# A change to a kernel

A Trainium2 kernel in raw Bass for eight cores. Each change is traced through the code before it is run; then its result is given, and at the end why.

## The inputs

From the reference program:

~~~python
D_MODEL = 1024
BATCH = 8
SEQ = 8192
DEPTH = 1
EPS = 1e-6
D_FF = 2816
A_WIDTH = 1024
A_GROUPS = 8
A_GROUP_DIM = A_WIDTH // A_GROUPS
A_CHUNK = 128
B_HEADS = 4
B_KEY_DIM = D_MODEL // 2
B_VAL_DIM = D_MODEL
B_HEAD_K = B_KEY_DIM // B_HEADS
B_HEAD_V = B_VAL_DIM // B_HEADS
B_GATE_RANK = 16
B_GATE_TAU = 16.0
B_CHUNK = 64
IN_SIZES = (A_WIDTH, A_WIDTH,
            B_KEY_DIM, B_KEY_DIM,
            B_VAL_DIM, B_VAL_DIM,
            B_GATE_RANK,
            2 * D_MODEL)
D_IN = sum(IN_SIZES)
kernel_name = "hybrid_gmlp_gla_macaron_block"
def setup_inputs(seed: int = 0) -> dict:
    key = jax.random.key(seed)
    ks = iter(jax.random.split(key, 32))
    L = DEPTH
    def w(shape, fan_in):
        return jax.random.normal(next(ks), shape, jnp.float32) * fan_in ** -0.5
    def gain(shape):
        return 1.0 + 0.1 * jax.random.normal(next(ks), shape, jnp.float32)
    def small(shape, scale):
        return scale * jax.random.normal(next(ks), shape, jnp.float32)
    return {
        "x": jax.random.normal(next(ks), (BATCH, SEQ, D_MODEL), jnp.float32),
        "ffn1_norm": gain((L, D_MODEL)),
        "ffn1_w_in": w((L, D_MODEL, 2 * D_FF), D_MODEL),
        "ffn1_w_out": w((L, D_FF, D_MODEL), D_FF),
        "mix_norm": gain((L, D_MODEL)),
        "w_in": w((L, D_MODEL, D_IN), D_MODEL),
        "b_gate": small((L, 2 * D_MODEL), 0.1),
        "a_ln_gain": gain((L, A_WIDTH)),
        "a_ln_bias": small((L, A_WIDTH), 0.02),
        "a_w_s": w((L, A_GROUPS, A_CHUNK, A_CHUNK), A_CHUNK),
        "a_b_s": gain((L, A_GROUPS, A_CHUNK)),
        "b_w_alpha": w((L, B_GATE_RANK, B_KEY_DIM), B_GATE_RANK),
        "b_b_alpha": small((L, B_KEY_DIM), 0.5),
        "b_head_norm": gain((L, B_HEADS, B_HEAD_V)),
        "w_proj_a": w((L, A_WIDTH, D_MODEL), A_WIDTH),
        "w_proj_b": w((L, B_VAL_DIM, D_MODEL), B_VAL_DIM),
        "w_o": w((L, D_MODEL, D_MODEL), D_MODEL),
        "ffn2_norm": gain((L, D_MODEL)),
        "ffn2_w_in": w((L, D_MODEL, 2 * D_FF), D_MODEL),
        "ffn2_w_out": w((L, D_FF, D_MODEL), D_FF),
        "final_norm": gain((D_MODEL,)),
    }
~~~

## The kernel

This version passes the check below. Parts that the changes do not touch are left out, as marked.

~~~python
import bisect
import numpy as np
from contextlib import ExitStack
import concourse.bass as bass
import concourse.mybir as mybir
from concourse.bass_utils import run_bass_kernel_spmd
F32 = mybir.dt.float32
BF16 = mybir.dt.bfloat16
AF = mybir.ActivationFunctionType
ALU = mybir.AluOpType
D = 1024
DFF = 2816
NF = DFF // 128
T = 512
# ... lines 15 to 19 left out
NRING = 5
# ... lines 21 to 31 left out
class Op:
    __slots__ = ("eng", "fn", "deps", "idx", "signal", "sigidx", "dma", "sem", "semval",
                 "cost", "lat", "tab", "dcost", "order", "start", "end", "alloc", "pts", "prio")
class Prog:
    ENGS = ("pe", "act", "dve", "pool", "sp")
    SEM_NS = 90
    AHEAD = {"pe": 200, "act": 30, "dve": 30, "pool": 30, "sp": 400}
# ... lines 39 to 44 left out
    def add(self, eng, fn, reads=(), writes=(), dma_sem=None, cost=100, lat=0, tab=None, dcost=0,
            alloc=(), after=(), prio=None):
        i = len(self.ops)
        deps = set(after)
        for k in reads:
            w = self.lw.get(k)
            if w is not None:
                deps.add(w)
        for k in writes:
            w = self.lw.get(k)
            if w is not None:
                deps.add(w)
            r = self.rd.get(k)
            if r:
                deps.update(r)
        for k in writes:
            self.lw[k] = i
            self.rd[k] = []
        for k in reads:
            if k in self.rd:
                self.rd[k].append(i)
            else:
                self.rd[k] = [i]
        deps.discard(i)
        op = Op()
        op.eng, op.fn, op.deps, op.idx = eng, fn, deps, i
        op.signal, op.sigidx = False, -1
        op.dma = dma_sem is not None
        op.sem, op.semval = dma_sem, 0
        op.cost, op.lat, op.tab, op.dcost = cost, lat, tab, dcost
        op.order = -1
        op.start = op.end = 0
        op.alloc = list(alloc)
        op.pts = {k for k in list(reads) + list(writes) if isinstance(k, PT)}
        op.prio = i if prio is None else prio
        for p in op.pts:
            p.ops.append(i)
            p.left += 1
        self.ops.append(op)
        return i
    def schedule(self):
        ops = self.ops
        n = len(ops)
        succ = [[] for _ in range(n)]
        left = [0] * n
        for op in ops:
            left[op.idx] = len(op.deps)
            for d in op.deps:
                succ[d].append(op.idx)
# ... lines 94 to 113 left out
        allocs = [h for h in heads if ops[h[1]].alloc]
# ... lines 115 to 118 left out
        while done < n:
# ... lines 120 to 127 left out
            for e in self.ENGS:
                if e in cache:
                    pick = cache[e]
                else:
# ... lines 132 to 136 left out
                    for pr, j in ready[e]:
                        if pr > cap and (e != "pool" or not ops[j].dma or pr > edge + self.DMA_AHEAD):
                            continue
                        s, banks = max(t, rt[j]), None
                        if e == "pe":
                            k = len(ops[j].alloc)
# ... lines 143 to 145 left out
                            if k:
                                s, banks = max(s, fb[k + spare - 1][0]), [b for _, b in fb[:k]]
# ... lines 148 to 160 left out
            for p, b in zip(op.alloc, banks or ()):
# ... lines 162 to 172 left out
            if op.dma:
# ... lines 174 to 179 left out
            order[e].append(op)
# ... lines 181 to 196 left out
    def finalize(self):
        ops = self.ops
        self.schedule()
        for e in self.ENGS:
            for op in self.order[e]:
                if op.dma:
# ... lines 203 to 205 left out
        for op in ops:
            keep = set()
            for d in op.deps:
# ... lines 209 to 211 left out
                keep.add(d)
# ... lines 213 to 217 left out
        seen = {e: {x: 0 for x in self.ENGS} for e in self.ENGS}
        clock = {}
        for op in self.seq:
            known = seen[op.eng]
            need = {}
            keep = set()
            for d in sorted(op.deps, key=lambda i: -pos[i]):
                o = ops[d]
                if o.dma:
                    keep.add(d)
# ... lines 228 to 232 left out
            for e, (v, d) in need.items():
                if any(clock[d2].get(e, 0) >= v for e2, (v2, d2) in need.items() if e2 != e):
                    continue
                keep.add(d)
# ... lines 237 to 241 left out
            for d in keep:
                if not ops[d].dma:
                    ops[d].signal = True
            c = dict(known)
            if not op.dma:
# ... lines 247 to 255 left out
    def emit(self, nc, es):
# ... lines 257 to 259 left out
        for e in self.ENGS:
            n = self.sig_cnt[e] // EPOCH + 1
            eng_sems[e] = [es.enter_context(nc.semaphore(f"e_{e}_{k}")) for k in range(n)]
        dma_sems = {name: es.enter_context(nc.semaphore(f"d_{name}")) for name in self.dma_cnt}
        block = es.enter_context(nc.Block())
        def run(engname, e):
            waited = {}
            table = None
            tail = {op.sem for op in self.order["sp"][-2:]}
# ... lines 269 to 273 left out
            for k, op in enumerate(self.order[engname]):
                if engname == "sp" and k == len(self.order["sp"]) - 2:
                    close([name for name in self.dma_cnt if name not in tail])
                need = {}
                for d in op.deps:
                    o = ops[d]
                    if o.dma:
# ... lines 281 to 299 left out
                if op.dma:
# ... lines 301 to 303 left out
            if engname == "sp":
                close(list(self.dma_cnt))
        @block.tensor
        def _(e):
            run("pe", e)
        @block.scalar
        def _(e):
            run("act", e)
        @block.vector
        def _(e):
            run("dve", e)
        @block.gpsimd
        def _(e):
            run("pool", e)
        @block.sync
        def _(e):
            run("sp", e)
# ... lines 321 to 325 left out
def build_nc(n_tok=SEQ):
    assert n_tok % T == 0
    n_pass = n_tok // T
# ... lines 329 to 331 left out
    def dram_in(name, shape):
        return nc.dram_tensor(name, list(shape), F32, kind="ExternalInput").ap()
    x_d = dram_in("x", (n_pass, 8, 128, T))
    w_src = {
        "f1i": dram_in("w_f1i", (11, 128, 4096)),
# ... lines 337 to 341 left out
    wst2_d = dram_in("w_f1s", (2, 4, 128, 1024))
    walr_d = dram_in("walr", (128, 256))
    cols_d = dram_in("cols", (128, 96))
# ... lines 345 to 348 left out
    y_d = nc.dram_tensor("y", [n_pass, 8, 128, T], F32, kind="ExternalOutput").ap()
    x2_d = nc.dram_tensor("s_x2", [8, 128, T], F32, kind="Internal").ap()
    w_scr = {k: nc.dram_tensor("s_" + k, list(v.shape[:-1]) + [v.shape[-1] + 64], BF16,
                               kind="Internal").ap()[:, :, 0:v.shape[-1]] for k, v in w_src.items()}
    def sb(name, shape, dt):
        return es.enter_context(nc.sbuf_tensor("sb_" + name, list(shape), dt))
    layout = [("x0", 16), ("x1", 16), ("h0", 8), ("h1", 8), ("B", 22), ("u", 8), ("mt", 8), ("vb", 8),
# ... lines 356 to 363 left out
    class Buf:
        def __init__(self, start, dt, chunk, shift=0):
            self.g, self.dt, self.n = at_g[start] + shift if isinstance(start, str) else start, dt, chunk
            self.size = chunk * (4 if dt is F32 else 2) // 1024
        def ap(self, c=0, k=1):
            if self.dt is F32:
                o = self.g * 256 + c * self.n
                return arena[:, o:o + k * self.n]
            o = self.g * 512 + c * self.n
            return arena_b[:, o:o + k * self.n]
        def key(self, c=0, k=1):
            a = self.g + c * self.size
            return [("A", i) for i in range(a, a + k * self.size)]
    X = [Buf("x0", F32, T), Buf("x1", F32, T), Buf("EE", F32, T)]
    H = [Buf("h0", BF16, T), Buf("h1", BF16, T), Buf("u", BF16, T, 44)]
    BB = [Buf("B", BF16, T), Buf("u", BF16, T), Buf("u", BF16, T, 22)]
    XR = Buf("u", F32, T, 44)
    WST = [Buf("u", F32, 1024, 22), Buf("EE", F32, 1024)]
    TMP = Buf("B", F32, T, 16)
    G = Buf("B", F32, 1024)
    Gh = Buf("B", F32, 512)
    U = Buf("u", BF16, T)
    MT = Buf("mt", BF16, T)
    V = Buf("vb", BF16, 512)
    OGT = Buf("og", BF16, T)
    EE = Buf("EE", F32, T)
    OG = Buf("EE", BF16, 1024)
    AT = Buf("at", F32, T)
    SQ = Buf("sq", F32, T)
    ACC = Buf("acc", F32, T)
    SQB = Buf("sqb", BF16, T)
    SQ0, SQ1 = Buf("u", BF16, T), Buf("u", F32, T, 8)
    ALR = Buf("alr", BF16, T)
    RS = [Buf("rstd", F32, T), Buf("tabA", F32, T), Buf("tabA", F32, T, 2)]
    RH = Buf("h1", F32, T, 6)
# ... lines 399 to 403 left out
    RING = [Buf(at_g["ring"] + 8 * i, BF16, 4096) for i in range(NRING)]
# ... lines 405 to 408 left out
    ones_b = sb("ones_b", (128, 128), BF16)
    smask = sb("smask", (128, T), F32)
    cols = sb("cols", (128, 96), F32)
# ... lines 412 to 414 left out
    CN_F1, CN_MX, CN_F2, CN_FIN, CN_BG, CN_HG = 0, 8, 16, 24, 32, 48
# ... lines 416 to 426 left out
    def pa(p, a=0, z=512):
        return ps[p.bank][:, a:z]
# ... lines 429 to 439 left out
    def pe(items, reads, writes, n=512, start=True, stop=True, alloc=(), after=()):
        items = [(o, list(pp)) for o, pp in items]
        k = sum(len(pp) for _, pp in items)
        def fn(e):
            ins = None
            for o, pp in items:
                m = len(pp)
                oa = o()
                for i, (l, r) in enumerate(pp):
                    ins = e.matmul(oa, l, r, start=start and i == 0, stop=stop and i == m - 1)
            return ins
        return P.add("pe", fn, reads, writes, cost=c_mm(n, k), lat=PE_LAT, alloc=alloc, after=after)
    def act(fn, reads, writes, n=512, k=1, tab=None, cost=None, after=()):
        return P.add("act", fn, reads, writes, cost=cost or c_act(n, k), lat=75, tab=tab, after=after)
    def dve(fn, reads, writes, n=512, k=1, fast=1, after=()):
        return P.add("dve", fn, reads, writes, cost=c_dve(n, k, fast), lat=90, after=after)
    def pool(fn, reads, writes, cost):
        return P.add("pool", fn, reads, writes, cost=cost, lat=60)
    DMA_PLAIN, DMA_CAST = 1 / 335.0, 1 / 280.0
    def dma(eng, out, in_, reads, writes, sem, nbytes, cast=False, after=()):
        return P.add(eng, lambda e: e.dma_start(out=out, in_=in_), reads, writes, dma_sem=sem,
                     cost=550 if eng == "pool" else 60, dcost=nbytes * (DMA_CAST if cast else DMA_PLAIN),
                     after=after)
    bg = []
    def step(n=1):
        for _ in range(min(n, len(bg))):
# ... lines 466 to 468 left out
    seen = set()
    casts = []
    def next_slot():
        slot = state["wcnt"] % NRING
        state["wcnt"] += 1
        return slot
    def stream(kind, j, after=(), dst=None, store=True):
        src, scr = w_src[kind][j], w_scr[kind][j]
        n = src.shape[-1]
        slot = next_slot() if dst is None else None
        buf, q = (RING[slot], f"{slot}") if dst is None else (dst, f"e{dst.g}")
        d = buf.ap()[:, 0:n]
        if (kind, j) not in seen:
            seen.add((kind, j))
            dma("pool", d, src, [], buf.key(), f"wc{q}", 128 * n * 4, cast=True, after=after)
            if store:
                dma("sp", scr, d, buf.key(), [("scr", kind, j)], f"ws{q}", 128 * n * 2)
        else:
            dma("sp", d, scr, [("scr", kind, j), ("scr", kind, j, 0)], buf.key(), f"w{q}", 128 * n * 2, after=after)
        return slot if dst is None else dst
    def stream_staged(kind, j, hook=None, at=1):
        slot = next_slot()
        loads = []
        del casts[:]
        seen.add((kind, j))
        for g in range(4):
            loads.append(dma("sp", WST[j].ap(g), wst2_d[j, g], [], WST[j].key(g),
                             f"wst{j}{g}", 524288))
            kk = Buf(RING[slot].g, BF16, 1024).key(g)
            casts.append(act(lambda e, g=g: e.copy(out=RING[slot].ap()[:, g * 1024:(g + 1) * 1024], in_=WST[j].ap(g)),
                             WST[j].key(g), kk, n=1024))
            if g == at and hook:
                hook()
        return slot, loads
    def store_w(slot, kind, j, after=()):
        dma("sp", w_scr[kind][j], RING[slot].ap(), RING[slot].key(), [("scr", kind, j)], f"ws{slot}", 1048576,
            after=after)
    def convert(name, after):
        i = MW[name]
        seen.add(("mw", i))
        dma("pool", w_scr["mw"][i], w_src["mw"][i], [], [("scr", "mw", i)], f"cv{i}", 2097152, cast=True, after=after)
    def convert_p(j, after):
        i = MW[f"p{j}"]
        seen.add(("mw", i))
# ... lines 513 to 515 left out
        dma("pool", scr[:, 0:2048], src[:, 0:2048], [], [("scr", "mw", i, 0)], f"pc{j}", 1048576, cast=True,
            after=after)
        dma("sp", pst.ap(), src[:, 2048:4096], [], pst.key(), f"ps{j % 2}", 1048576, after=after if j < 2 else ())
        for kc in range(8):
            act(lambda e, kc=kc: e.activation(
                out=half.ap()[:, kc * 256:(kc + 1) * 256], in_=pst.ap()[:, kc * 256:(kc + 1) * 256],
                func=AF.Copy, scale=cols[:, CN_HG + kc:CN_HG + kc + 1]),
                pst.key() + [("cols",)], half.key(), n=256)
        dma("sp", scr[:, 2048:4096], half.ap(), half.key(), [("scr", "mw", i)], f"pw{j % 2}", 524288)
    def stream_p(j):
        i = MW[f"p{j}"]
        slot = next_slot()
        seen.add(("mw", i))
        src = w_src["mw"][i]
        half = Buf(RING[slot].g, BF16, 2048)
        pst = Buf("B", F32, 2048, 8 * (j % 2))
        dma("pool", half.ap(0), src[:, 0:2048], [], half.key(0), f"pc{slot}", 1048576, cast=True,
            after=state["hold"])
        dma("sp", pst.ap(), src[:, 2048:4096], [], pst.key(), f"ps{j % 2}", 1048576, after=state["hold"])
        def scale(e):
            ins = None
            for kc in range(8):
                ins = e.tensor_scalar(out=half.ap(1)[:, kc * 256:(kc + 1) * 256],
                                      in0=pst.ap()[:, kc * 256:(kc + 1) * 256],
                                      scalar1=cols[:, CN_HG + kc:CN_HG + kc + 1], scalar2=1.0,
# ... lines 541 to 545 left out
    def mws(name):
        new = ("mw", MW[name]) not in seen
        if name[0] == "p":
            slot = stream_p(int(name[1])) if new else stream("mw", MW[name])
            return slot, RING[slot].ap().rearrange("p (g k n) -> p g k n", g=2, k=8)
        slot = stream("mw", MW[name], after=state["hold"] if new and name != "g0" else ())
        return slot, wview(slot, 8, 512)
    def wview(slot, k, n):
        return RING[slot].ap()[:, 0:k * n].rearrange("p (k n) -> p k n", k=k)
    def v(fn, r, w, n=512):
        return dve(fn, r, w, n=n)
    def setup0():
        v(lambda e: e.memset(ones_b[:], 1.0), [], [("ones",)])
        v(lambda e: e.memset(negh, -0.5), [], [("negh",)], n=8)
        v(lambda e: e.memset(neg16, -0.5), [], [("negh",)], n=16)
        act(lambda e: e.activation(out=small[:, 176:180], in_=negh, func=AF.Exp), [("negh",)], [("warm",)],
            n=4, tab=TAB_EXP)
    def setup():
# ... lines 564 to 569 left out
        dma("sp", u_st, umask_d, [], k_u, "c2", 65536)
        dma("sp", walr_st, walr_d, [], k_w, "c3", 131072)
        dma("sp", wal_st, wal_d, [], k_wal, "c4", 262144)
        dma("sp", wst_st, wst_d, [], k_ws, "c5", 524288)
        dma("sp", bs_st, bs_d, [], k_bs, "c6", 524288)
# ... lines 575 to 608 left out
        for part in range(3):
# ... lines 610 to 612 left out
            for half in range(2):
                pe([(lambda p=pp[half]: pa(p), [(ones_b[:], hi[:, half * 512:(half + 1) * 512])])],
                   [("ones",)] + k_hi, [pp[half]], start=part == 0, stop=part == 2,
                   alloc=[pp[half]] if part == 0 else ())
        def tabf(e):
            ins = None
            for g in range(8):
                ins = e.scalar_tensor_tensor(
                    out=TABA.ap()[:, g * 128:(g + 1) * 128], in0=pa(pp[g // 4], (g % 4) * 128, (g % 4 + 1) * 128),
                    scalar=cols[:, CN_LB + g:CN_LB + g + 1], in1=bs_st[:, g * 128:(g + 1) * 128],
                    op0=ALU.mult, op1=ALU.add)
# ... lines 624 to 628 left out
    NSETS = [([0, 1, 2, 3], ACC), ([0, 1], ACC), ([2], Buf("sq", F32, T, 6)), (range(7), ACC)]
    def norm_sq(b, c, ns=0, quick=False, after=(), late=()):
        tiles, acc = NSETS[ns]
        i = tiles[c % len(tiles)]
        buf = SQ1 if ns == 3 else SQ
        sq, ksq = (acc.ap(), acc.key()) if c == 0 else (buf.ap(i), buf.key(i))
        act(lambda e: e.activation(out=sq, in_=X[b].ap(c), func=AF.Square), X[b].key(c), ksq, after=after)
        if c > 0:
            o, ko = (SQB.ap(), SQB.key()) if c == 7 and quick else (acc.ap(), acc.key())
            dve(lambda e: e.tensor_tensor(out=o, in0=acc.ap(), in1=sq, op=ALU.add), acc.key() + ksq, ko, after=late)
# ... lines 639 to 643 left out
    def norm_head(r=0, ns=0, quick=False):
        if not quick:
            acc = NSETS[ns][1]
            dve(lambda e: e.tensor_reduce(out=nrm[:, 0:16], in_=acc.ap().rearrange("p (b t) -> p b t", t=32),
                                          axis=mybir.AxisListType.X, op=ALU.add, apply_transpose=True),
# ... lines 649 to 655 left out
            dve(lambda e: e.tensor_reduce(out=nrm[0:32, 64:80],
                                          in_=nrm[0:32, 0:64].rearrange("p (q b) -> p b q", q=4),
                                          axis=mybir.AxisListType.X, op=ALU.add),
                [("nrm", 0), ("nrm", 1)], [("nrm", 2)], n=64)
            sm = nrm[0:32, 64:80]
            pool(lambda e: e.tensor_scalar(out=sm, in0=sm, scalar1=1.0 / D, scalar2=EPS, op0=ALU.mult, op1=ALU.add),
# ... lines 662 to 674 left out
        pe([(lambda: pa(p), [(ones_b[:], SQB.ap())])], [("ones",)] + SQB.key(), [p], alloc=[p])
        rstd_of(p, r)
    def norm_finish(b, cn, hb=None, r=0, ns=0, quick=False):
        def one(c):
            src = X[b].ap(c)
            dst, key = (src, X[b].key(c)) if hb is None else (H[hb].ap(c), H[hb].key(c))
            dve(lambda e: e.scalar_tensor_tensor(
                out=dst, in0=src, scalar=cols[:, cn + c:cn + c + 1], in1=RS[r].ap(), op0=ALU.mult, op1=ALU.mult),
                X[b].key(c) + RS[r].key() + [("cols",)], key, n=560)
        return [lambda: norm_head(r, ns, quick)] + [lambda c=c: one(c) for c in range(8)]
    def raw_in(b, cn, hb, c, eng):
        g = cols[:, cn + c:cn + c + 1]
        if eng == "act":
            act(lambda e: e.activation(out=H[hb].ap(c), in_=X[b].ap(c), func=AF.Copy, scale=g),
                X[b].key(c) + [("cols",)], H[hb].key(c), n=560)
        else:
            return dve(lambda e: e.tensor_scalar(out=H[hb].ap(c), in0=X[b].ap(c), scalar1=g, scalar2=1.0,
                                                 op0=ALU.mult, op1=ALU.mult),
                       X[b].key(c) + [("cols",)], H[hb].key(c), fast=1.7)
    def load_x(p, b=None, src=None, after=(), cc=range(8), q="sp"):
        b = p % 2 if b is None else b
        last = None
        for c in cc:
            s_ = x_d[p, c] if src is None else src[c]
            last = dma(q, X[b].ap(c), s_, [] if src is None else [("x2s", c)], X[b].key(c), f"x{b}{c}",
                       128 * T * 4, after=after)
        return last
    def store_y(p, c, after=()):
        b = p % 2
        dma("sp", y_d[p, c], X[b].ap(c), X[b].key(c), [("y", b, c)], f"y{b}{c}", 128 * T * 4, after=after)
    def dense(p, pairs, wkeys, keys, cuts=None):
        cuts = [0] + list(cuts or []) + [len(pairs)]
        for a, z in zip(cuts[:-1], cuts[1:]):
            kk = [k for x in keys[a:z] for k in x]
            last = pe([(lambda a=a, z=z: pa(p), pairs[a:z])], wkeys + kk, [p], start=a == 0, stop=z == len(pairs),
                      alloc=[p] if a == 0 else ())
        return last
    def HK(hb):
        return [H[hb].key(c) for c in range(8)]
    def ffn_evict(ba, bb, B, c, r, late=False):
        i = next_at()
        if r is None:
            act(lambda e: e.activation(out=AT.ap(i), in_=pa(ba), func=AF.Silu), [ba], AT.key(i), tab=TAB_SILU)
            dve(lambda e: e.tensor_tensor(out=B.ap(c), in0=pa(bb), in1=AT.ap(i), op=ALU.mult),
                [bb] + AT.key(i), B.key(c))
            return
        dve(lambda e: e.tensor_tensor(out=AT.ap(i), in0=pa(ba), in1=RS[r].ap(), op=ALU.mult),
            [ba] + RS[r].key(), AT.key(i))
        act(lambda e: e.activation(out=AT.ap(i), in_=AT.ap(i), func=AF.Silu), AT.key(i), AT.key(i), tab=TAB_SILU)
        if late:
            dve(lambda e: e.tensor_tensor(out=B.ap(c), in0=pa(bb), in1=AT.ap(i), op=ALU.mult),
                [bb] + AT.key(i), B.key(c))
            return
        i2 = next_at()
        dve(lambda e: e.tensor_tensor(out=AT.ap(i2), in0=pa(bb), in1=RS[r].ap(), op=ALU.mult),
            [bb] + RS[r].key(), AT.key(i2))
        dve(lambda e: e.tensor_tensor(out=B.ap(c), in0=AT.ap(i), in1=AT.ap(i2), op=ALU.mult),
            AT.key(i) + AT.key(i2), B.key(c))
    def ffn_in(hb, slot, j, B, r=None, late=False):
        W = RING[slot].ap().rearrange("p (g k n) -> p g k n", g=4, k=8)
        wk = Buf(RING[slot].g, BF16, 1024)
        last = None
        for jj in range(2):
            tiles = []
            for g in (2 * jj, 2 * jj + 1):
                p = PT()
                last = dense(p, [(W[:, g, kc, :], H[hb].ap(kc)) for kc in range(8)], wk.key(g), HK(hb))
                tiles.append(p)
# ... lines 743 to 757 stand in the diff
        return last
    def ffn_row(slot, m, B, cut=True):
        W = slot.ap()[:, 0:NF * 128].rearrange("p (k n) -> p k n", k=NF)
        p = PT()
        last = dense(p, [(W[:, kc, :], B.ap(kc)) for kc in range(NF)], slot.key(), [B.key(c) for c in range(NF)],
                     ((14, 18, 20, 21) if m == 0 else (18,) if m == 1 else None) if cut else None)
        return p, last
    def ffn_out(b, slot, m, B, ns=0, quick=False, scale=None):
        p, last = ffn_row(RING[slot], m, B, ns == 0)
        if scale is not None:
            dve(lambda e: e.tensor_tensor(out=pa(p), in0=pa(p), in1=scale.ap(), op=ALU.mult), [p] + scale.key(), [p])
        dve(lambda e: e.scalar_tensor_tensor(
            out=X[b].ap(m), in0=pa(p), scalar=0.5, in1=X[b].ap(m), op0=ALU.mult, op1=ALU.add),
            [p] + X[b].key(m), X[b].key(m))
        norm_sq(b, m, ns, quick)
        return last
    def ffn_out2(slot, m, B):
        i = m % 4
        dma("sp", XR.ap(i), x_d[2, m], [], XR.key(i), f"xr{i}", 262144)
        p, last = ffn_row(RING[slot], m, B, False)
        dve(lambda e: e.scalar_tensor_tensor(
            out=XR.ap(i), in0=pa(p), scalar=0.5, in1=XR.ap(i), op0=ALU.mult, op1=ALU.add),
            [p] + XR.key(i), XR.key(i))
        dma("sp", x2_d[m], XR.ap(i), XR.key(i), [("x2s", m)], f"xs{i}", 262144)
        return last
    def ffn(b, hb, kin, kout, hooks=None):
        hooks = hooks or {}
        for j in range(11):
            ffn_in(hb, stream(kin, j), j, BB[0])
        flush()
        for m in range(8):
            ffn_out(b, stream(kout, m), m, BB[0])
            if m in hooks:
                hooks[m]()
    def ffn_last(b, hb):
        for j in range(11):
            (ffn_in_wide if j == 0 else ffn_in)(hb, stream("f2i", j), j, BB[0], 0)
        sl = [RING[stream("f2o", m)] if m < 5 else stream("f2o", m, dst=Buf("u", BF16, 4096, 8 * (m - 5)))
              for m in range(8)]
        YT = Buf("u", F32, T, 24)
        yl = y_d[n_pass - 1].rearrange("c p n -> (c p n)")
        def piece(a, z):
            n = z - a
            end = z == T
            ph = PT()
            for m in range(8):
# ... lines 804 to 806 left out
                for k0, k1 in zip(cuts[:-1], cuts[1:]):
                    pe([(lambda p=p: pa(p, 0, n), [(W[:, kc, :], BB[0].ap(kc)[:, a:z]) for kc in range(k0, k1)])],
                       sl[m].key() + [k for c in range(k0, k1) for k in BB[0].key(c)], [p], n=n,
                       start=k0 == 0, stop=k1 == NF, alloc=[p] if k0 == 0 else ())
                xs = X[b].ap(m)[:, a:z]
                kx = [("xp", m, a)]
                dve(lambda e, p=p, xs=xs: e.scalar_tensor_tensor(
                    out=xs, in0=pa(p, 0, n), scalar=0.5, in1=xs, op0=ALU.mult, op1=ALU.add),
                    [p] + X[b].key(m), kx, n=n)
# ... lines 816 to 822 left out
                if end and m > 5:
                    sq, ksq = Buf("sq", BF16, T).ap(m)[:, 0:n], Buf("sq", BF16, T).key(m)
# ... lines 825 to 828 left out
                    if m == 6:
                        pe([(lambda: pa(ph, 0, n), [(ones_b[:], SQB.ap()[:, 0:n])])], [("ones",)] + SQB.key(), [ph],
                           n=n, alloc=[ph], stop=False)
                    pe([(lambda: pa(ph, 0, n), [(ones_b[:], sq)])], [("ones",)] + ksq, [ph], n=n, start=False,
# ... lines 833 to 839 left out
                if m > 0:
                    t, kt_ = (SQB.ap()[:, 0:n], SQB.key()) if m == (5 if end else 7) else (ACC.ap()[:, 0:n],
                                                                                                   ACC.key())
                    dve(lambda e, t=t, oi=oi: e.tensor_tensor(out=t, in0=ACC.ap()[:, 0:n], in1=oi, op=ALU.add),
                        ACC.key() + ko, kt_, n=n)
                gain("act" if end else "pool")
            if not end:
                pe([(lambda: pa(ph, 0, n), [(ones_b[:], SQB.ap()[:, 0:n])])], [("ones",)] + SQB.key(), [ph], n=n,
                   alloc=[ph])
# ... lines 849 to 853 left out
            def scaled(m, k):
                src = X[b].ap(m, k).rearrange("p (c n) -> p c n", c=k)[:, :, a:z]
# ... lines 856 to 864 left out
            for h in range(2):
                o = 1024 * a + 512 * n * h
                dma("sp", yl[o:o + 512 * n].rearrange("(p c) -> p c", p=128),
# ... lines 868 to 871 left out
    def decay_alr(hb):
        p = PT()
        def fn(e):
            ins = None
            for kc in range(8):
                j = kc % 4
                ins = e.matmul(ps[p.bank][32 * j:32 * j + 32, :], walr[:, kc, :], H[hb].ap(kc),
                               start=kc < 4, stop=kc >= 4, tile_position=(0, 32 * j))
            return ins
        P.add("pe", fn, [("walr",)] + [k for x in HK(hb) for k in x], [p], cost=640, lat=PE_LAT, alloc=[p])
# ... lines 882 to 884 left out
        for q in range(1, 4):
            o, ko = (t, AT.key(i)) if q < 3 else (ALR.ap()[0:32, :], [("alr", 0)] + ALR.key())
            dve(lambda e, q=q, o=o: e.tensor_tensor(out=o, in0=pa(p)[32 * q:32 * q + 32, :], in1=t, op=ALU.add),
# ... lines 888 to 894 left out
        decay_ps[:] = [PT() for _ in range(4)]
        pp = list(decay_ps)
# ... lines 897 to 903 left out
        return lambda: P.add("pe", heads, ALR.key() + [("wal4",)], pp, cost=430, lat=PE_LAT, alloc=pp)
    decay_ps = []
    def decay_head(h, par):
# ... lines 907 to 913 left out
        dve(lambda e: e.tensor_tensor_scan(out=E2, data0=smask[:], data1=AT.ap(i), initial=0.0,
                                           op0=ALU.mult, op1=ALU.add),
# ... lines 916 to 929 left out
    def feat(slot, W, lo, hb):
        p = PT()
        dense(p, [(W[:, kc, lo:lo + 128], H[hb].ap(kc)) for kc in range(8)], RING[slot].key(), HK(hb))
        return p
    def tok(slot, W, s, hb):
        p = PT()
        dense(p, [(H[hb].ap(kc)[:, s * 128:(s + 1) * 128], W[:, kc, :]) for kc in range(8)],
              RING[slot].key(), HK(hb))
        return p
    def mix_k(hb):
        slot, W = mws("k")
        for h in range(4):
# ... lines 942 to 944 left out
            if h % 2 == 1:
                state["tk"] = P.add("sp", lambda e, h=h: e.dma_start_transpose(
# ... lines 947 to 950 left out
        slot, W = mws("q")
# ... lines 952 to 957 left out
    def scores(s):
        tk = slice(s * 128, (s + 1) * 128)
        p = PT()
        pe([(lambda h=h: pa(p, h * 128, (h + 1) * 128), [(MT.ap(4 + h)[:, tk], MT.ap(h)[:, tk])]) for h in range(4)],
           MK + MQ, [p], n=128, alloc=[p])
# ... lines 963 to 965 left out
    def state_step(s, par):
# ... lines 967 to 969 left out
        for hp in range(2):
            p = PT()
            pe([(lambda h=h, p=p: pa(p, (h % 2) * 256, (h % 2) * 256 + 256),
                 [(KTv[:, h, s, :], V.ap(2 * s + h // 2)[:, (h % 2) * 256:(h % 2) * 256 + 256])])
                for h in (2 * hp, 2 * hp + 1)], KT.key(hp) + V.key(2 * s + hp), [p], n=256, alloc=[p])
            def up(e, hp=hp, p=p):
                ins = None
                for h in (2 * hp, 2 * hp + 1):
                    a = (h % 2) * 256
                    ins = e.scalar_tensor_tensor(out=R.ap(hp)[:, a:a + 256], in0=R.ap(hp)[:, a:a + 256],
                                                 scalar=dp[:, 4 * h + sp_:4 * h + sp_ + 1],
                                                 in1=pa(p, a, a + 256), op0=ALU.mult, op1=ALU.add)
# ... lines 982 to 1001 left out
    def mix_vb(hb, par):
        sl = [mws("vb0"), mws("vb1")]
        for s in range(NSUB):
            for half in range(2):
                p = tok(*sl[half], s, hb)
                act(lambda e, s=s, half=half, p=p: e.copy(out=V.ap(2 * s + half), in_=pa(p)),
# ... lines 1008 to 1013 left out
    def rsqrt_small(ap, mul, add, n, keys):
        pool(lambda e: e.tensor_scalar(out=ap, in0=ap, scalar1=mul, scalar2=add, op0=ALU.mult, op1=ALU.add),
# ... lines 1016 to 1018 left out
    def layer_norm(s):
        bn, mvv, _ = st(s)
# ... lines 1021 to 1052 left out
    def out_chunk(s):
        tk = slice(s * 128, (s + 1) * 128)
        _, _, ss = st(s)
# ... lines 1056 to 1058 left out
        for hp in range(2):
            pe([(lambda h=h: o_ap(h), [(SC.ap(s)[:, h * 128:(h + 1) * 128],
# ... lines 1061 to 1063 left out
               SC.key(s) + V.key(2 * s + hp) + SBF.key(s) + MQ, [po[hp]], n=256, alloc=[po[hp]])
# ... lines 1065 to 1082 left out
        t = P.add("sp", lambda e: e.dma_start_transpose(out=OGTv[:, :, tk], in_=OG.ap(s)), OG.key(s),
# ... lines 1084 to 1086 left out
    def spatial(m):
        p = PT()
        pe([(lambda s=s: pa(p, s * 128, (s + 1) * 128), [(Uv[:, m, s * 128:(s + 1) * 128], WsTm[:, m, :])])
            for s in range(NSUB)], U.key(m) + [("WsTm",)], [p], n=128, alloc=[p])
        tmp = EE.ap(4 + m % 2)
        dve(lambda e: e.scalar_tensor_tensor(
# ... lines 1093 to 1095 left out
            op0=ALU.mult, op1=ALU.add), [p, ("cols",)] + TABA.key(), EE.key(4 + m % 2), n=560)
# ... lines 1097 to 1110 left out
    def mix_gate(hb, hooks=()):
        for j in range(4):
# ... lines 1113 to 1116 left out
            for jj in range(2):
# ... lines 1118 to 1129 left out
                dense(b4, [(Wp[:, 0, kc, jj * 128:(jj + 1) * 128], U.ap(kc)) for kc in range(8)],
                      RING[sp_].key(), [U.key(c) for c in range(8)], (4, 6, 7) if m == 0 else None)
                dve(lambda e, i1=i1, b4=b4, tb=tb: e.scalar_tensor_tensor(
                    out=TMP.ap(tb), in0=AT.ap(i1), scalar=1.0, in1=pa(b4), op0=ALU.add, op1=ALU.mult),
                    AT.key(i1) + [b4], TMP.key(tb))
                dense(b3, [(Wp[:, 1, kc, jj * 128:(jj + 1) * 128], OGT.ap(kc)) for kc in range(8)],
                      RING[sp_].key(), [OGT.key(c) for c in range(8)])
                dve(lambda e, i2=i2, b3=b3: e.scalar_tensor_tensor(
                    out=AT.ap(i2), in0=AT.ap(i2), scalar=1.0, in1=pa(b3), op0=ALU.add, op1=ALU.mult),
                    AT.key(i2) + [b3], AT.key(i2))
                dve(lambda e, i2=i2, tb=tb, m=m: e.tensor_tensor(
                    out=MT.ap(m), in0=TMP.ap(tb), in1=AT.ap(i2), op=ALU.add),
                    AT.key(i2) + TMP.key(tb), MT.key(m))
                step(1)
    def mix_out(b, hooks=(), raw=None):
        for g in range(2):
            slot, W = mws(f"wo{g}")
            for mi in range(4):
                m = 4 * g + mi
                p = PT()
                dense(p, [(W[:, kc, mi * 128:(mi + 1) * 128], MT.ap(kc)) for kc in range(8)],
                      RING[slot].key(), [MT.key(c) for c in range(8)], (6, 7) if m < 2 else None)
                dve(lambda e, m=m, p=p: e.scalar_tensor_tensor(
                    out=X[b].ap(m), in0=pa(p), scalar=0.5, in1=X[b].ap(m), op0=ALU.mult, op1=ALU.add),
                    [p] + X[b].key(m), X[b].key(m))
                norm_sq(b, m)
                if raw is not None:
                    raw_in(b, CN_F2, raw, m, "act")
                step(1)
                if m in hooks:
                    hooks[m]()
    later = []
    def decay_hooks(hb, par):
        return {1: lambda: later.append(decay_alr(hb)), 2: lambda: (later.pop()(), decay_head(0, par)), 3: lambda: decay_head(1, par),
# ... lines 1164 to 1182 stand in the diff
        for c in (0, 1, 2, 3, 7):
            pe([(lambda: pa(p), [(ones_b[:], SQ0.ap(c))])], [("ones",)] + SQ0.key(c), [p], start=c == 0, stop=c == 7,
               alloc=[p] if c == 0 else (), after=raws[c:c + 1])
        rstd_of(p, 0)
        load_x(1, cc=range(5))
# ... lines 1188 to 1197 stand in the diff
        cast2 = P.lw[RING[slot[2]].key()[0]]
        slot[3] = stream("f1i", 3, after=[loads[3]], store=False)
        slot[4] = stream("f1i", 4, after=[cast2], store=False)
        lx[2] = load_x(2, 2, after=[cast2])
        ffn_in(0, slot[1], 1, BB[0], 0, True)
        ffn_in(1, slot[1], 1, BB[1], 1, True)
        order = [(b, j) for j in (2, 3, 4) for b in (0, 1)] + [(2, j) for j in range(5)] + [
            (b, j) for j in range(5, 11) for b in range(3)]
        names = ["k", "q", "vb0", "vb1", "va0", "va1", "r0", "r1", "u0", "u1"]
        for b, j in order:
            if (b, j) == (2, 0):
                flush()
            if j not in slot:
                slot[j] = stream("f1i", j)
            e = ffn_in(b, slot[j], j, BB[b], b if b < 2 else None, True)
            if b == 1 and j == 2:
                bg.extend([(lambda c=c, e=e: [norm_sq(2, i, 0, after=[e]) for i in (c, c + 1)]) for c in (0, 2, 4, 6)])
                bg.extend(norm_finish(2, CN_F1, 2, 2))
            if (b, j) in ((2, 0), (2, 1), (1, 2), (1, 3), (1, 4)):
                store_w(slot[j], "f1i", j, after=[e])
            if b == 0 and j >= 3:
                convert(names.pop(0), [e])
        pool(lambda e: e.tensor_copy(out=RH.ap(), in_=RS[1].ap()), RS[1].key(), RH.key(), 1000)
        setup()
        slot = {}
        for t in range(11):
            for b, m in ((2, t - 3), (0, t), (1, t - 1)):
                if not 0 <= m < 8:
                    continue
                if m not in slot:
                    slot[m] = stream("f1o", m)
                if b < 2:
                    e = ffn_out(b, slot[m], m, BB[b], 1 + b, b == 0, (RS[0], RH)[b])
                else:
                    e = ffn_out2(slot[m], m, BB[b])
                if b == 0 and m in (1, 4):
# ... lines 1234 to 1245 left out
    def shared_f2(fin):
        load_x(2, 2, x2_d)
        slot = {}
        for b, j in [(0, 0), (0, 1), (1, 0), (1, 1)] + [(b, j) for j in range(2, 11) for b in range(2)]:
# ... lines 1250 to 1253 left out
            if (b, j) == (0, 4):
                bg.extend([(lambda c=c: norm_sq(2, c)) for c in range(8)])
            if (b, j) == (1, 10):
                bg.extend(norm_finish(2, CN_MX, 0))
            ffn_in(b, slot[j], j, BB[b])
        slot = {}
        hooks = decay_hooks(0, 0)
        for t in range(9):
            for b, m in ((0, t), (1, t - 1)):
# ... lines 1263 to 1266 left out
                ffn_out(b, slot[m], m, BB[b], 1 + b)
# ... lines 1268 to 1282 left out
    for p in range(n_pass):
# ... lines 1284 to 1295 left out
        if p > 2 and not last:
            load_x(p + 1)
# ... lines 1298 to 1300 left out
        if p == 2 and not last:
            load_x(p + 1, after=va)
        r = mix_r(hm, b)
        if p == 2:
            load_x(2, 0, x2_d, after=r)
        mix_u(hm)
        if p > 1 and not last:
            bg.extend([(lambda c=c, b=b: (norm_sq(1 - b, c), norm_sq(1 - b, c + 1))) for c in range(0, 8, 2)])
            bg.extend([lambda: None] + norm_finish(1 - b, CN_F1, h1))
        if p == 0:
            mix_gate(hm, {3: lambda: later.append(decay_alr(1))})
# ... lines 1312 to 1329 left out
        ffn(1 - b, h1, "f1i", "f1o")
# ... lines 1331 to 1337 left out
def _colmat(v):
    v = np.asarray(v, np.float32).reshape(-1, 128)
    return v.T
def _tiles(w, cols):
    w = w[:, cols]
    k = w.shape[0] // 128
    return w.reshape(k, 128, -1).transpose(1, 0, 2).reshape(128, -1)
def make_in_maps(inputs, n_tok=SEQ, n_cores=8):
    f = lambda k: np.ascontiguousarray(np.asarray(inputs[k], np.float32))
    n_pass = n_tok // T
    ar = np.arange
    cols = np.zeros((128, 96), np.float32)
# ... lines 1350 to 1352 left out
    cols[:, 24:32] = _colmat(f("final_norm"))
    cols[:, 32:48] = _colmat(f("b_gate")[0])
    cols[:, 48:56] = _colmat(f("b_head_norm")[0].reshape(-1))
    cols[:, 60] = EPS
    cols[:, 61] = 1.0
    cols[:, 64:72] = _colmat(f("a_ln_gain")[0])
    cols[:, 72:80] = _colmat(f("a_ln_bias")[0])
    cols[:, 80:84] = _colmat(f("b_b_alpha")[0])
    wst = np.ascontiguousarray(f("a_w_s")[0].transpose(2, 0, 1)).reshape(128, 1024)
    bs = np.ascontiguousarray(np.broadcast_to(f("a_b_s")[0].reshape(1, 1024), (128, 1024)))
    wal = np.zeros((4, 32, 512), np.float32)
    wal[:, 0:16] = f("b_w_alpha")[0]
    def ffn_in(w):
        return np.stack([np.concatenate([_tiles(w, o + 128 * (2 * j + jj) + ar(128)) for jj in range(2)
                                         for o in (0, DFF)], axis=1) for j in range(11)])
    def ffn_out(w):
        return np.stack([_tiles(w, np.r_[128 * m:128 * m + 128]) for m in range(8)])
    win = f("w_in")[0]
    wpa, wpb, wo = f("w_proj_a")[0], f("w_proj_b")[0], f("w_o")[0]
    starts = {"u0": C_U, "u1": C_U + 512, "va0": C_VA, "va1": C_VA + 512, "q": C_Q, "k": C_K,
              "vb0": C_VB, "vb1": C_VB + 512, "r0": C_R, "r1": C_R + 512}
    mix = []
    for name in MW_NAMES:
        if name in starts:
            mix.append(_tiles(win, starts[name] + ar(512)))
        elif name[0] == "g":
            j = int(name[1])
            mix.append(_tiles(win, np.r_[C_G + 256 * j:C_G + 256 * j + 256,
                                         C_G + 1024 + 256 * j:C_G + 1024 + 256 * j + 256]))
        elif name[0] == "p":
            j = int(name[1])
            c = 256 * j + ar(256)
            mix.append(np.concatenate([_tiles(wpa, c), _tiles(wpb, c)], axis=1))
        else:
# ... lines 1387 to 1393 stand in the diff
        "walr": np.ascontiguousarray(np.concatenate(
            [_tiles(win, C_ALR + ar(16)).reshape(128, 8, 16), np.zeros((128, 8, 16), np.float32)],
            axis=2).reshape(128, 256)),
        "cols": cols, "wst": wst, "bs_bc": bs, "wal4": wal.reshape(128, 512),
        "umask": np.triu(np.ones((128, 128), np.float32)),
    }
    x = f("x")
    maps = []
    for c in range(n_cores):
# ... lines 1403 to 1408 stand in the diff
    outs = []
    for y in ys:
        y = np.array(y, np.float32)
        flat, last = y[-1].reshape(-1), np.empty((8, 128, T), np.float32)
        for a, z in ((0, 256), (256, 416), (416, 512)):
            last[:, :, a:z] = flat[1024 * a:1024 * z].reshape(2, 128, 4, z - a).transpose(0, 2, 1, 3).reshape(8, 128, z - a)
        y[-1] = last
        outs.append(y.transpose(0, 3, 1, 2).reshape(n_tok, D))
    return np.stack(outs, axis=0)
_NC_CACHE = {}
def kernel(**inputs):
    n_tok = SEQ
    if n_tok not in _NC_CACHE:
        _NC_CACHE[n_tok] = build_nc(n_tok)
    nc = _NC_CACHE[n_tok]
    in_maps = make_in_maps(inputs, n_tok, 8)
    res = run_bass_kernel_spmd(nc, in_maps, core_ids=list(range(8)))
    return unpack([r["y"] for r in res.results], n_tok)
~~~

## The check

Each version is built for the chip and then run in the instruction-level simulator with its race detector on. The run must end, and the outputs must be finite and agree with the reference within bounds. A version can fail by a data race, a semaphore race, a deadlock, NaN or inf, wrong values, a read of memory that it has not written, or a refusal by the build. The simulator fills memory that was never written with NaN and refuses most reads of bytes that still belong to an earlier tile.

## Change 1, to the kernel above

~~~diff
--- before.py
+++ after.py
@@ -743,15 +743,17 @@
             ffn_evict(tiles[0], tiles[1], B, 2 * j + jj, r, late)
             step(1)
         return last
-    def ffn_in_wide(hb, slot, j, B, r=None, late=False):
+    def ffn_in_wide(hb, slot, j, B, r=None, late=False, fill=None):
         W = RING[slot].ap().rearrange("p (g k n) -> p g k n", g=4, k=8)
         tiles = [PT() for _ in range(4)]
         last = None
         for kc in range(8):
             for g in range(4):
                 last = pe([(lambda g=g: pa(tiles[g]), [(W[:, g, kc, :], H[hb].ap(kc))])],
-                          Buf(RING[slot].g, BF16, 1024).key(g) + H[hb].key(kc), [tiles[g]],
-                          start=kc == 0, stop=kc == 7, alloc=[tiles[g]] if kc == 0 else ())
+                          [("w0", kc)] + (Buf(RING[slot].g, BF16, 1024).key(g) if kc == 7 else []) + H[hb].key(kc),
+                          [tiles[g]], start=kc == 0, stop=kc == 7, alloc=[tiles[g]] if kc == 0 else ())
+            if fill:
+                fill(kc)
         for jj in range(2):
             ffn_evict(tiles[2 * jj], tiles[2 * jj + 1], B, 2 * j + jj, r, late)
             step(1)
@@ -1164,19 +1166,34 @@
                 4: lambda: decay_head(2, par), 5: lambda: decay_head(3, par)}
     def shared_f1():
         lx = [0, 0, 0]
-        dma("pool", cols[:], cols_d, [], [("cols",)], "c0", 50000)
-        load_x(0, cc=range(4), q="act")
+        dma("act", cols[:], cols_d, [], [("cols",)], "c0", 50000)
+        xf = x_d[0].rearrange("c p n -> (c p n)")
+        for q in range(3):
+            dma("act", X[0].ap(2 * q, 2), xf[131072 * q:131072 * q + 131072].rearrange("(p n) -> p n", p=128), [],
+                X[0].key(2 * q, 2), f"x0{2 * q}", 524288)
+        load_x(0, cc=[6], q="act")
         setup0()
         warm = PT()
-        pe([(lambda: pa(warm, 0, 128), [(ones_b[:], ones_b[:])]) for _ in range(95)], [("ones",)], [warm], n=180,
-           alloc=[warm])
-        slot = {0: stream_staged("f1i", 0)[0]}
-        lx[0] = load_x(0, cc=range(4, 8))
-        raws = [raw_in(0, CN_F1, 0, c, "dve") for c in range(8)]
+        def idle(n, after=()):
+            pe([(lambda: pa(warm, 0, 128), [(ones_b[:], ones_b[:])]) for _ in range(n)], [("ones",)], [warm], n=180,
+               alloc=() if after else [warm], after=after)
+        idle(72)
+        slot = {0: next_slot()}
+        seen.add(("f1i", 0))
+        wk = RING[slot[0]].g
+        for q in range(4):
+            dma("sp", WST[0].ap(q), wst2_d[0, q], [], WST[0].key(q), f"wst0{q}", 524288)
+            for k in (2 * q, 2 * q + 1):
+                casts.append(act(lambda e, q=q, k=k: e.copy(
+                    out=RING[slot[0]].ap().rearrange("p (g k n) -> p g k n", g=4, k=8)[:, :, k, :],
+                    in_=WST[0].ap(q).rearrange("p (k g n) -> p k g n", g=4, k=2)[:, k % 2]),
+                    WST[0].key(q), [("w0", k)] + [("A", wk + 2 * g + k // 4) for g in range(4)]))
+        lx[0] = load_x(0, cc=[7])
+        first, raws = list(casts), [raw_in(0, CN_F1, 0, c, "dve") for c in range(8)]
         p = PT()
         for c in range(8):
             act(lambda e, c=c: e.activation(out=SQ0.ap(c), in_=X[0].ap(c), func=AF.Square), X[0].key(c), SQ0.key(c),
-                after=casts[c:c + 1])
+                after=first[c:c + 1])
         for c in range(5, 8):
             dve(lambda e, c=c: e.tensor_tensor(out=SQ0.ap(c), in0=SQ0.ap(c - 1), in1=SQ0.ap(c), op=ALU.add),
                 SQ0.key(c - 1, 2), SQ0.key(c), after=raws[c:c + 1], fast=1.7)
@@ -1188,10 +1205,10 @@
         def rest():
             lx[1] = load_x(1, cc=range(5, 8))
         slot[1], loads = stream_staged("f1i", 1, rest, 0)
-        raws = [raw_in(1, CN_F1, 1, c, "dve") for c in range(8)]
-        ffn_in_wide(0, slot[0], 0, BB[0], 0, True)
+        early, raws = raws, [raw_in(1, CN_F1, 1, c, "dve") for c in range(8)]
+        ffn_in_wide(0, slot[0], 0, BB[0], 0, True, lambda k: idle(4, [early[k], first[k]]) if k < 4 else None)
         for c in range(8):
-            norm_sq(1, c, 3, True, late=raws[7:])
+            norm_sq(1, c, 3, True, late=[raws[min(c + 4, 7)]])
         norm_head(1, 3, True)
         ffn_in_wide(1, slot[0], 0, BB[1], 1, True)
         slot[2] = stream("f1i", 2, after=[loads[1]], store=False)
@@ -1387,7 +1404,9 @@
             mix.append(_tiles(wo, 512 * int(name[2]) + ar(512)))
     wf1 = ffn_in(f("ffn1_w_in")[0])
     shared = {
-        "w_f1i": wf1, "w_f1s": np.ascontiguousarray(wf1[0:2].reshape(2, 128, 4, 1024).transpose(0, 2, 1, 3)),
+        "w_f1i": wf1, "w_f1s": np.stack([
+            wf1[0].reshape(128, 4, 4, 2, 128).transpose(2, 0, 3, 1, 4).reshape(4, 128, 1024),
+            wf1[1].reshape(128, 4, 1024).transpose(1, 0, 2)]),
         "w_f1o": ffn_out(f("ffn1_w_out")[0]),
         "w_mix": np.stack(mix),
         "w_f2i": ffn_in(f("ffn2_w_in")[0]), "w_f2o": ffn_out(f("ffn2_w_out")[0]),
@@ -1403,6 +1422,7 @@
         m = dict(shared)
         m["x"] = np.ascontiguousarray(
             x[c, :n_tok, :].reshape(n_pass, T, 8, 128).transpose(0, 2, 3, 1))
+        m["x"][0, 0:6] = m["x"][0, 0:6].reshape(3, 2, 128, T).transpose(0, 2, 1, 3).reshape(6, 128, T)
         maps.append(m)
     return maps
 def unpack(ys, n_tok=SEQ):
~~~

### Trace

1. The hunks, in order.
 - `ffn_in_wide`: gains `fill`. Its matmuls now read `("w0", kc)` and `H[hb].key(kc)`, and read the ring granules only `if kc == 7`.
 - `shared_f1` head: `cols` goes from the Pool queue to the ACT queue (semaphore `c0`). Chunks 0 to 5 of x arrive as three paired DMAs (`x00`, `x02`, `x04`), and chunks 6 and 7 singly.
 - Warm-up: `idle(72)` replaces 95 matmuls in the tile `warm`. Weight tile 0 is staged by `kc` pairs, with eight ACT casts that write `("w0", k)` and ring granules.
 - Second half: `early`/`raws`, a `fill` lambda, and a new `late` list for `norm_sq`.
 - Host: `w_f1s` gets a new layout for tile 0, and `x[0, 0:6]` is permuted.

2. Does the x permutation match the paired load? The host takes six chunks as (3, 2, 128, 512), transposes to (3, 128, 2, 512) and stores that. The kernel slices `xf[131072 * q:131072 * q + 131072]`, which is 2·128·512 elements, as `(p n)` with n = 1024. Partition p receives chunk 2q and then chunk 2q+1, which is what `X[0].ap(2 * q, 2)` spans. `key(2q, 2)` names 2·2 = 4 granules. For q = 2 the slice ends at 393216, and chunk 6 starts there unpermuted. The right side is copied by the final reshape, so the self-assignment is sound.

3. Does the weight layout match? `wf1[0]` is (128, g 4, q 4, k 2, n 128), transposed to (q, p, k, g, n). The cast reads `"p (k g n) -> p k g n"` at `[:, k % 2]`, giving (p, g, n), and writes `[:, :, k, :]` of the ring view `(g k n)`. At q = 0 it handles k = 0, 1; at q = 3, k = 6, 7. Tile 1 keeps the old split. The values land correctly.

4. Are the cast keys right? A ring g-block is 1024 bf16 = 2 KiB = granules `wk+2g` and `wk+2g+1`. Each k is 128 bf16 = 256 bytes, so k = 0..3 fall in the first granule and k = 4..7 in the second, as `k // 4` says. For the first use, matmul kc waits for `("w0", kc)`. At kc = 7 it also reads `key(g)`, whose last writers are casts 3 and 7. That use is ordered.

5. Is `warm` safe across the fills? `idle(72)` allocates; later calls pass `alloc=()` and name `[warm]` in writes, so they stay counted in the tile's operations. `first` is copied with `list(casts)` before `stream_staged` executes `del casts[:]`. It holds 8 indices, and `early` holds the DVE indices of `raw_in`. The lambda runs inside the call, after the tuple assignment bound both names. With k < 4 the indices are in range.

6. Are the semaphores still consistent? Chunks 0, 2, 4 and 6 use `x0c` from ACT, and later refills come from SP. Those refills write the same X keys, so they carry dependencies on earlier readers, which themselves waited for the load. Plain copies issued from ACT are a legal path: the Trainium skill's DMA page lists ACT as an HWDGE issuer. No cast is involved in `cols`. The `late` change only relaxes an extra edge: `norm_sq` still reads `X[1].key(c)` and writes keyed buffers.

7. Who else calls `ffn_in_wide`? `ffn_last` does: `(ffn_in_wide if j == 0 else ffn_in)(hb, stream("f2i", j), j, BB[0], 0)`. Here the slot holds tile 0 of `f2i`, filled by `stream`. In the `seen` case that is `dma("sp", d, scr, ..., buf.key(), f"w{q}", ...)`. Its write set is the eight ring granules; it never writes `("w0", k)`. The same holds for the Pool branch.

8. Question: do the matmuls of kc = 0..6 in that call wait for the DMA? `P.add` builds dependencies only from `reads`, `writes` and `after`. At kc = 0, g = 0 the reads are `("w0", 0)` and `H[hb].key(0)`. The last writer of `("w0", 0)` is the ACT cast at the kernel's start, long complete. `H[hb].key(0)` is written by the activation engine or DVE preparing h, with no tie to the ring. The write is the PSUM tile, freshly allocated. No dependency names the DMA. The middle trip kc = 3 is the same with `("w0", 3)`. Only kc = 7 adds `Buf(RING[slot].g, BF16, 1024).key(g)` and so waits on `w{slot}`. That leaves 28 of 32 matmuls reading `W[:, g, kc, :]` with no wait.

9. Could another instruction on PE have already waited for this DMA? The slot comes from `next_slot()` inside the call's arguments, so this call is the first consumer of that load. Previous consumers of the slot waited for an earlier value of `w{slot}`. Later slots have other semaphores, and their loads are for later calls, so PE has no reason to wait for them before kc 0 to 6. A wait by PE on ACT or DVE work for h gives nothing either, since those engines do not read the ring. The h input here is unnormalised, as `r = 0` scales at eviction and `raw_in` prepares it per chunk in `mix_out`, so it does not even hold PE back for long.

10. Does the reverse direction hold, an older reader of the slot against the DMA? The DMA still depends on the slot's recorded readers, which for ordinary calls are all of them. In wide calls kc = 7 is recorded and follows kc = 0..6 through the PSUM tile. That direction closes; only load-before-read is open.

11. The call site of `ffn_last` in the main loop is among the lines left out, but its output layout, `yl = y_d[n_pass - 1]` with pieces, is what `unpack` undoes for `y[-1]`, so the last pass runs it.

12. Weighing. The front of the kernel is consistent in values, keys and semaphores. The certain fault is in the last pass: SP's load into the ring slot and PE's weight reads for kc 0 to 6 have nothing between them. This is unordered on any schedule, so the race detector should report it before stale weights could show as wrong output. The bytes were written earlier by other tiles' weights, so NaN is not expected. Forecast: a data race on the ring slot.

Verdict before the run: it fails with a data race (chance of passing: 4 in 100).

### Result

The version read memory that it had not written, or went out of bounds.

~~~text
RuntimeError: Attempt to read data for sbuf tensor sb_arena (id: 6) accessed memory that's uninitialized
~~~

## Trying a fix

Step 8 found the open load: in `ffn_last`, matmuls kc 0 to 6 name only `("w0", kc)` for weights. The ring lies in `sb_arena`, the message's tensor; id 6 is its number. Likely the simulator treats the pending load's bytes as unwritten, so its read check stopped before a race report.

~~~diff
--- before.py
+++ after.py
@@ -751,5 +751,6 @@
             for g in range(4):
                 last = pe([(lambda g=g: pa(tiles[g]), [(W[:, g, kc, :], H[hb].ap(kc))])],
-                          [("w0", kc)] + (Buf(RING[slot].g, BF16, 1024).key(g) if kc == 7 else []) + H[hb].key(kc),
+                          [("w0", kc)] + (Buf(RING[slot].g, BF16, 1024).key(g) if kc == 7 or not fill else [])
+                          + H[hb].key(kc),
                           [tiles[g]], start=kc == 0, stop=kc == 7, alloc=[tiles[g]] if kc == 0 else ())
             if fill:
~~~

Only the first call passes `fill`, and its slot is written by the eight casts under `("w0", k)`. Every other wide call now names both granules of each weight block at every kc, so it waits for its load. The second call for tile 0 waits for casts 3 and 7, which precede it without a cycle. No tile or semaphore is added. The remaining risk is a second fault behind the first, in left-out lines. Chance of passing: 88 in 100.

The patched version read memory that it had not written, or went out of bounds.

~~~text
RuntimeError: Attempt to read data for sbuf tensor sb_arena (id: 6) accessed memory that's uninitialized
~~~

### A second try, on top of the first

The unchanged message shows that the first try named the wrong cause for it; the missing wait of step 8 was still real, and its cure stays. The `sb_arena` bytes are weight tile 0 at the kernel's start. `act` only stores its lambda, and emission calls it after `shared_f1` has returned. The new cast binds `q=q, k=k` but looks up `slot[0]` late. By then `slot = {}` has rebound the name, and `slot[0]` is the f1o slot. With 11 f1i slots taken from 0, that is likely 11 % 5 = 1, not 0. All eight casts write there, while the matmuls' views, built at once, read ring slot 0, still unwritten. `stream_staged` kept `slot` local, so the change's inlining set it off. The repair binds the number when the lambda is made; `wk` and the fill lambda are evaluated in time.

~~~diff
--- before.py
+++ after.py
@@ -1186,6 +1186,6 @@
             dma("sp", WST[0].ap(q), wst2_d[0, q], [], WST[0].key(q), f"wst0{q}", 524288)
             for k in (2 * q, 2 * q + 1):
-                casts.append(act(lambda e, q=q, k=k: e.copy(
-                    out=RING[slot[0]].ap().rearrange("p (g k n) -> p g k n", g=4, k=8)[:, :, k, :],
+                casts.append(act(lambda e, q=q, k=k, s=slot[0]: e.copy(
+                    out=RING[s].ap().rearrange("p (g k n) -> p g k n", g=4, k=8)[:, :, k, :],
                     in_=WST[0].ap(q).rearrange("p (k g n) -> p k g n", g=4, k=2)[:, k % 2]),
                     WST[0].key(q), [("w0", k)] + [("A", wk + 2 * g + k // 4) for g in range(4)]))
~~~

With `s=slot[0]` fixed at creation, the eight casts write the granules that their keys name, and each matmul of tile 0 follows the cast of its kc. The casts also stop touching another slot outside their keys. Schedule, counts and space stay the same. The paired x loads and the host layout agree by recount. What remains is a fault in left-out lines or one hidden until now, which seems unlikely. Chance of passing: 93 in 100.

The patched version passed the check.

The run confirms the late-bound `slot` as the cause of the message. It does not prove that the first try's hunk is needed: that hunk alone left the message unchanged, and no run had the second hunk without it. Nothing ran on a chip. The patch cures the fault. It gives up only the second wide call's freedom to start before casts 3 and 7. The first forecast's "its slot is written by the eight casts" was false until the second patch.

## Why change 1 failed

The deciding rule is Python's late binding of closures: a free name is looked up when the lambda is called, and a default argument is one way to fix its value earlier. Before the change, `stream_staged` had its own integer `slot`, which nothing reassigned. The keys came from `wk`, bound early, so the dependencies looked right. A chip would be harmed too: its matmuls would multiply whatever bytes the slot held.

The trace in hindsight. Step 3 went wrong: "The values land correctly." It checked the index arithmetic but assumed that `slot[0]` is evaluated where the lambda is written. Reading `lambda e, q=q, k=k:` against the later `slot = {}` in the same function would have shown the fault. Step 4 checked `wk`, and so missed that key and address disagree. Step 5 asked about binding times, but only for `first`, `early` and the fill lambda. Step 12's "consistent in values, keys" falls with steps 3 and 4, and its forecast of a data race was not the failure reported.

The race of steps 7 to 9 follows from the printed key lists, provided that `ffn_last` is called; its call is among the lines left out, and step 11 infers it. The uninitialized read came first, so no run reported that race. The patched version lacks it: `if kc == 7 or not fill` restores the ring keys for every kc in the `ffn_last` call, since only the first early call passes `fill`.

To carry over. When a change moves an instruction builder into a function whose closures run later, check each free name in the lambda for a later rebinding in that function, or a later change to the object that it names, and check that the address is computed from the same value as the dependency keys.
